# A change to a kernel

A Trainium2 kernel in raw Bass. Each change is traced through the code before it is run; then its result is given, and at the end why.

## The inputs

From the reference program:

~~~python
D_MODEL = 1024
BATCH = 1
SEQ = 256
DEPTH = 1
M_HEADS = 4
M_HEAD_DIM = 128
M_WIDTH = M_HEADS * M_HEAD_DIM
M_CONV = 4
M_CHUNK = 64
A_HEADS = 8
A_HEAD_DIM = 64
A_WIDTH = A_HEADS * A_HEAD_DIM
MOBA_BLOCK = 256
MOBA_TOPK = 3
Q_BLOCK = 64
ROPE_THETA = 10000.0
D_FF = ((8 * D_MODEL + 3 * 256 - 1) // (3 * 256)) * 256
N_MOD = 6
IN_SPLITS = (M_WIDTH, M_WIDTH, M_WIDTH, M_WIDTH, M_HEADS, M_HEADS, A_WIDTH, A_WIDTH, A_WIDTH, D_MODEL, D_MODEL)
D_IN = 4 * M_WIDTH + 2 * M_HEADS + 3 * A_WIDTH + 2 * D_MODEL
F_GATE_OFFSET = 4 * M_WIDTH + M_HEADS
RMS_EPS = 1e-6
POOL_WINDOWS = (2, 4, 8, 16)
N_POOL_GROUPS = len(POOL_WINDOWS)
POOL_GROUP_DIM = D_MODEL // 8
POOL_WIDTH = N_POOL_GROUPS * POOL_GROUP_DIM
SSD_WIDTH = D_MODEL
SSD_HEAD_DIM = 64
SSD_HEADS = SSD_WIDTH // SSD_HEAD_DIM
SSD_GROUPS = 2
HEADS_PER_GROUP = SSD_HEADS // SSD_GROUPS
SSD_STATE = 128
SSD_CONV = 4
SSD_CHUNK = 128
CONV_DIM = SSD_WIDTH + 2 * SSD_GROUPS * SSD_STATE
PEER_HEADS = 8
D_KEY = 256
def setup_inputs(seed=0):
    out = dict(first_inputs(seed))
    for name, value in second_inputs(seed + 1).items():
        if name != "x":
            out[name + "_2"] = value
    return out
def setup_inputs(seed=0):
    import zlib
    import numpy as np
    out = dict(_drawn_inputs(seed))
    spreads = {}
    factors = {'ada_b': 2.704,
     'norm1_g': 8.0,
     'norm2_g': 7.099,
     'conv_b': 64.0,
     'm_norm_g': 8.0,
     'norm_mix_2': 6.003,
     'norm_ffn_2': 22.064,
     'pool_b_2': 8.0,
     'pool_scale_2': 3.61,
     'conv_b_2': 21.836,
     'd_skip_2': 200.0,
     'ssd_norm_2': 36.118,
     'norm_final_2': 25.711}
    for name, (base, spread) in spreads.items():
        noise = np.random.default_rng([zlib.crc32(name.encode()), seed]).standard_normal(out[name].shape)
        drawn = base * np.exp(spread * noise) if base else spread * noise
        out[name] = jnp.asarray(drawn.astype(out[name].dtype))
    for name, factor in factors.items():
        out[name] = (out[name] * factor).astype(out[name].dtype)
    return out
~~~

## The kernel

This version passes the check below. Parts that the changes do not touch are left out, as marked.

~~~python
from contextlib import ExitStack, contextmanager
import concourse.bass as bass
from concourse import mybir
F32 = mybir.dt.float32
F32R = mybir.dt.float32r
I32 = mybir.dt.int32
U32 = mybir.dt.uint32
ALU = mybir.AluOpType
ACT = mybir.ActivationFunctionType
AX = mybir.AxisListType
P = 128
T = 256
NT = T // P
D = 1024
KC = D // P
MH, MD = 4, 128
# ... lines 17 to 22 left out
POOLS = (2, 4, 8, 16)
NPOOL = len(POOLS)
XBC = 12
MIXC = NPOOL + KC
Z2_Z, Z2_POOL = XBC, XBC + KC
QH, NK, TOPK = 8, 128, 16
EPS = 1e-6
# ... lines 30 to 39 left out
for _name, _width in (
    ("ada_b", 48), ("norm1", 8), ("norm2", 8), ("normf", 8), ("b_feat", Z_N), ("conv_w", 32), ("conv_b", 8),
    ("m_norm", 4), ("ada_b2", 48), ("norm_mix", 8), ("norm_ffn", 8), ("norm_final", 8), ("pool_b", 4),
    ("pool_scale", 4), ("conv_w2", 48), ("conv_b2", 12), ("d_skip", 8), ("ssd_norm", 8), ("b_i", 1), ("b_f", 1),
    ("dt_bias", 1), ("a_log", 1), ("inv_freq", 32),
):
    COLS[_name] = (sum(w for _, w in COLS.values()), _width)
NCOLS = sum(w for _, w in COLS.values())
STREAM = (("gates", 1), ("tok", 16), ("feat", 28), ("proj", 8), ("wout", 8), ("gateup", 44), ("down", 22),
          ("dt", 1), ("win2", 24), ("wout2", 12), ("query", 16), ("expert_down", 128), ("expert_up", 128))
UNITS = sum(n for _, n in STREAM)
# ... lines 51 to 57 stand in the diff
          ("xs_tok", 4), ("cb", 2), ("ssd", 8), ("pool", 4), ("wout2", 4), ("scores", 16), ("picksT", 3))
BANKS = 4
DVE_LOWERS = 128
DVE_FIRST = 61
DVE_LAST = 127
# ... lines 63 to 65 left out
def starts(stages):
    at, n = {}, 0
    for name, count in stages:
        at[name] = n
        n += count
    return at
A_AT, D_AT = starts(RING_A), starts(RING_D)
BESIDE_Z = {8: ("qkT", 0), 9: ("qkT", 2), 10: ("qkT", 4), 11: ("qkT", 6), 17: ("probsT", 0), 18: ("probsT", 2),
            19: ("probsT", 4), 20: ("probsT", 6), 21: ("attn", 0), 22: ("attn", 2)}
MIXER_BANKS = {}
for _u in range(2 * MH, Z_N):
    MIXER_BANKS["z", _u] = A_AT["mixers"] + len(MIXER_BANKS)
# ... lines 78 to 84 left out
class Count:
    def __init__(self):
        self.n = 0
        self.loop = None
    def value(self, back=0):
        return self.n - back if self.loop is None else self.loop + (self.n - back)
@contextmanager
def repeat(eng, times, per):
    before = {c: c.n for c in per}
# ... lines 94 to 100 left out
class Own:
    def __init__(self, eng, sem):
        self.eng, self.sem, self.count = eng, sem, Count()
    def __call__(self, ins):
        ins.then_inc(self.sem, 1)
        self.count.n += 1
        self.eng.wait_ge(self.sem, self.count.value())
class Fill:
    def __init__(self, pe, psum, ready, drained):
        self.pe, self.psum, self.ready, self.drained, self.count = pe, psum, ready, drained, Count()
    def bank(self):
        n = self.count.n
        self.count.n += 1
        assert n >= BANKS or self.count.loop is None
        if n >= BANKS:
            self.pe.wait_ge(self.drained, self.count.value(BANKS))
        return self.psum[:, n % BANKS, :]
    def full(self, ins):
        ins.then_inc(self.ready, 1)
class Empty:
    def __init__(self, eng, psum, ready, drained):
        self.eng, self.psum, self.ready, self.drained, self.count = eng, psum, ready, drained, Count()
    def bank(self):
        n = self.count.n
        self.count.n += 1
        self.eng.wait_ge(self.ready, self.count.value())
        return self.psum[:, n % BANKS, :]
    def free(self, ins, settle=False):
        ins.then_inc(self.drained, 1)
        if settle:
            self.eng.wait_ge(self.drained, self.count.value())
def two_mixers_program(nc, x, c, c_2, pos, cols_in, bias_tok, pool_w, keys, ada, ada2, gates, tok, feat, proj,
                       wout, gateup, down, dt, win2, wout2, query, expert_down, expert_up, out):
    with ExitStack() as ctx:
        def sb(name, shape, dt=F32):
            return ctx.enter_context(nc.sbuf_tensor(name, shape, dt))
        sems = {}
        def sem(name):
            if name not in sems:
                sems[name] = ctx.enter_context(nc.semaphore(name))
            return sems[name]
        psA = ctx.enter_context(nc.psum_tensor("psA", [P, BANKS, 512], F32))
# ... lines 143 to 148 left out
        RAW, HI, LO, X_AT, M_AT, H_AT, ARENA = 0, 4096, 6144, 8192, 10240, 12288, 16384
# ... lines 150 to 152 left out
        xT = at_place("xT", X_AT, KC * T)[:, :].rearrange("p (k t) -> p k t", t=T)
        mT = at_place("mT", M_AT, KC * T)[:, :].rearrange("p (k t) -> p k t", t=T)
# ... lines 155 to 158 left out
        ident = sb("ident", [P, P])
        ones = sb("ones", [P, P])
# ... lines 161 to 163 left out
        mods = sb("mods", [P, 2, 48])
        scale_cols = sb("scale_cols", [P, 2, KC])
        eps = sb("eps", [P, 1])
        late = sb("late", [P, 2304])
        taken = [0]
        def part(tensor, at, *shape):
            n = 1
            for s in shape:
                n *= s
            v = tensor[:, at:at + n]
            names = "abcd"[:len(shape)]
            if len(shape) > 1:
                v = v.rearrange(f"p ({' '.join(names)}) -> p {' '.join(names)}",
                                **{k: s for k, s in zip(names[1:], shape[1:])})
            return v
# ... lines 179 to 194 left out
        xn = temp(KC, T)
# ... lines 196 to 218 left out
        after = ADA_SLOTS * D + 2 * D
# ... lines 220 to 224 left out
        mixT = part(arena, at, MIXC, T)
# ... lines 226 to 232 left out
        xn2 = part(arena, at, KC, T)
# ... lines 234 to 247 left out
        mix_hi, mix_lo = split_in("mix", ADA_SLOTS * D + 4096, MIXC)
# ... lines 249 to 255 left out
        U = arena[:, :].rearrange("p (e t) -> p e t", t=T)
# ... lines 257 to 259 left out
        small = part(late, 2048, 256)
        m_cols = part(small, 0, 2, MH, NT)
        mx = part(small, 16, 16)
        nmx = part(small, 32, 16)
        sums = part(small, 48, 16)
        rsums = part(small, 64, 16)
# ... lines 266 to 274 stand in the diff
        iota_k = rms[:, P:2 * P]
        top_v = part(late, 0, NT * QH, TOPK)
        pick_a = part(late, 256, NT * QH, TOPK)
        pick_b = part(late, 512, NT * QH, TOPK)
        idx = part(late, 768, NT * QH, 2, TOPK)
# ... lines 280 to 287 left out
        pick_ab = part(rinv, 0, NT * QH, TOPK).bitcast(U32)
        pick_u = part(mask_st, 0, NT * QH, TOPK).bitcast(U32)
        GROUPS = 2
# ... lines 291 to 293 left out
        def col(name, j=0, n=1, parts=P):
            a, w = COLS[name]
            assert j + n <= w
            return cols[0:parts, a + j:a + j + n]
# ... lines 298 to 302 left out
        a_ready, a_drained = sem("a_ready"), sem("a_drained")
        d_ready, d_drained = sem("d_ready"), sem("d_drained")
        block = ctx.enter_context(nc.Block())
        @block.sync
        def _(sp):
            sp.dma_start(cols[:, :], cols_in[:, :]).then_inc(sem("cols_in"), 16)
            sp.dma_start(c_row[:, 0, :], c.broadcast_to([P, D])).then_inc(sem("c_in"), 16)
            units, adas = Count(), Count()
            def load(src):
                n = units.n
                units.n += 1
                if n >= SLOTS:
                    v = 2 * (n - SLOTS) + 2
                    sp.wait_ge(lo_ready, v if units.loop is None else units.loop * 2 + v)
                sp.dma_start(raw[:, n % SLOTS * 1024:(n % SLOTS + 1) * 1024], src).then_inc(raw_full[n % SLOTS], 16)
            def load_ada(src):
# ... lines 319 to 322 left out
                sp.dma_start(ada_ring[:, n % ADA_SLOTS, :], src).then_inc(ada_full[n % ADA_SLOTS], 16)
# ... lines 324 to 334 left out
            sp.dma_start(xT[:, :, :], x[:, :, :]).then_inc(sem("x_in"), 16)
# ... lines 336 to 344 left out
            sp.dma_start(c_row[:, 1, :], c_2.broadcast_to([P, D])).then_inc(sem("c_in"), 16)
# ... lines 346 to 367 left out
            sp.wait_ge(d_drained, D_AT["down"] + 4)
# ... lines 369 to 377 left out
            sp.wait_ge(sem("y_ready"), KC)
            sp.dma_start(out[:, :, :], mT[:, :, :]).then_inc(sem("out_stored"), 16)
            sp.wait_ge(sem("out_stored"), 16)
        @block.gpsimd
        def _(pool):
# ... lines 383 to 392 left out
            nc.gpsimd.memset(ones[:, :], 1.0).then_inc(sem("consts"), 1)
# ... lines 394 to 411 left out
        def _(act):
            A = Empty(act, psA, a_ready, a_drained)
# ... lines 414 to 418 left out
            halves = Count()
# ... lines 420 to 422 left out
            def split_half():
# ... lines 424 to 427 left out
                if n % 2 == 0:
                    at = 16 * (n // 8 + 1)
                    act.wait_ge(raw_full[n // 2 % SLOTS], at if halves.loop is None else halves.loop * 2 + at)
                nc.scalar.copy(w_hi[:, n % SLOTS * HALF:(n % SLOTS + 1) * HALF],
                               raw[:, n % 8 * HALF:(n % 8 + 1) * HALF]).then_inc(hi_ready, 1)
# ... lines 433 to 449 stand in the diff
                    nc.scalar.activation(h_hi[:, j, :], sq[:, j, :], ACT.Identity, bias=shifts[:, j:j + 1],
                                         scale=1.0).then_inc(sem("h_hi"), 1)
# ... lines 452 to 458 stand in the diff
                nc.scalar.activation(r_e[0:n, :], r_abs[0:n, :], ACT.Exp, scale=-1.0).then_inc(sem("row_exp"), 1)
                if k == 0:
                    split(1)
                act.wait_ge(sem("row_u"), k + 1)
# ... lines 463 to 468 left out
            nc.scalar.activation(r_e[0:MH, :], r_t[0:MH, :], ACT.Exp, scale=-1.0).then_inc(sem("exp_m"), 1)
# ... lines 470 to 476 left out
            for j in range(2 * MH):
# ... lines 478 to 481 left out
                nc.scalar.activation(b[:, T:2 * T], b[:, 0:T], ACT.Identity,
                                     bias=col("b_feat", j)).then_inc(sem("qk_biased"), 1)
            def m_silu(first):
                for j in range(first, first + 4):
                    act.wait_ge(d_drained, D_AT["qk"] + j + 1)
                    nc.scalar.activation(convT[:, j, :], convT[:, j, :], ACT.Silu,
                                         bias=col("conv_b", j)).then_inc(sem("m_qk"), 1)
            def softmax_exp(first):
                act.wait_ge(sem("nmx"), first // 4 + 1)
                for h in range(first, first + 2):
                    for t in range(NT):
                        p = probs[:, h, 0:P] if t == 0 else probs[:, h, P:3 * P]
                        k = h * NT + t
                        nc.scalar.activation(p, p, ACT.Exp, bias=nmx[:, k:k + 1], scale=AD ** -0.5,
                                             accum_out=sums[:, k:k + 1]).then_inc(sem("exps"), 1)
            def m_decay_exp(first):
                for h in range(first, first + 2):
                    act.wait_ge(sem("m_args"), h + 1)
                    for t in range(NT):
                        a = mw[:, h, 0:T] if t == 0 else mw[:, h, T:3 * P]
                        nc.scalar.activation(a, a, ACT.Exp, bias=m_cols[:, 0, h, t:t + 1]).then_inc(sem("m_w"), 1)
            def z_sigmoid(a, b):
                act.wait_ge(a_drained, MIXER_BANKS["z", b - 1] + 1)
                nc.scalar.activation(zT[:, a:b, :], zT[:, a:b, :], ACT.Sigmoid).then_inc(sem("sig_ready"), 1)
            def m_root():
                act.wait_ge(sem("m_ms"), 1)
                nc.scalar.activation(m_stat[:, 3, :], m_stat[:, 2, :], ACT.Sqrt, bias=eps[:, 0:1],
                                     scale=1.0 / MD).then_inc(sem("m_rms"), 1)
            def upper_y(j):
                nc.scalar.copy(y_hi[:, j, :], ymT[:, j, :] if j < MH else yaT[:, j - MH, :]).then_inc(sem("y_hi"), 1)
            beside = {10: lambda: m_silu(0), 11: lambda: m_silu(4), 12: lambda: softmax_exp(0),
# ... lines 513 to 515 left out
            for u in range(8, Z_N):
                split_half()
                A.free(nc.scalar.activation(zT[:, u, :], A.bank()[:, 0:T], ACT.Identity,
                                            bias=col("b_feat", u)))
                if u in BESIDE_Z:
                    step, first = BESIDE_Z[u]
                    for j in range(first, first + 2):
# ... lines 523 to 527 left out
                        else:
                            A.free(nc.scalar.copy(yaT[:, j, :], b[:, 0:T]))
                if u in beside:
                    beside[u]()
                if u == 24:
                    act.wait_ge(a_drained, MIXER_BANKS["attn", 3] + 1)
# ... lines 534 to 536 left out
            for j in range(MH):
                act.wait_ge(d_drained, D_AT["ymT"] + j + 1)
# ... lines 539 to 541 left out
            def upper_m(j):
                act.wait_ge(sem("merged"), j + 1)
                nc.scalar.copy(h_hi[:, j, :], mT[:, j, :]).then_inc(sem("m_hi"), 1)
            for j in range(KC):
                split(1)
                if j >= 1:
                    upper_m(j - 1)
# ... lines 549 to 555 stand in the diff
            def gate(j):
                split(2)
                A.free(nc.scalar.activation(fT[:, j, :], A.bank()[:, 0:T], ACT.Silu))
            next_stage()
            for j in range(2):
                gate(j)
            f_upper(0)
            with repeat(act, 5, {A.count: 4, halves: 16}) as i:
# ... lines 564 to 567 left out
            for at, n, src in ((0, T, mask_st[:, :]), (T, P, mask_st[:, 0:P])):
                nc.scalar.copy(mask_r[:, at:at + n], src).then_inc(sem("decay_consts"), 1)
            nc.scalar.copy(ident_r, ident[:, :]).then_inc(sem("decay_consts"), 1)
            for at in (0, P, 2 * P):
                nc.scalar.copy(u_rows[0:LOW_ROWS + SH, at:at + P],
                               mask_st[0:LOW_ROWS + SH, P:T]).then_inc(sem("decay_consts"), 1)
            next_stage()
# ... lines 575 to 582 stand in the diff
            nc.scalar.activation(a_col[0:SH, 0:1], col("a_log", parts=SH), ACT.Exp).then_inc(sem("a_exp"), 1)
            log1p_exp(1)
            def xbc_silu(j):
                act.wait_ge(d_drained, D_AT["xbc"] + j + 1)
                nc.scalar.activation(xbcT[:, j, :], xbcT[:, j, :], ACT.Silu,
                                     bias=col("conv_b2", j)).then_inc(sem("xbc"), 1)
# ... lines 589 to 598 left out
            for j in range(KC):
                if j < KC - 1:
                    split(1)
                A.free(nc.scalar.activation(z2T[:, Z2_Z + j, :], A.bank()[:, 0:T], ACT.Silu))
# ... lines 603 to 605 left out
            act.wait_ge(d_drained, D_AT["dt_cols"] + 1)
            for h in range(SH):
                if h % 2 == 0 and h // 2 < NPOOL:
                    A.free(nc.scalar.copy(z2T[:, Z2_POOL + h // 2, :], A.bank()[:, 0:T]))
                if h >= 4:
                    act.wait_ge(d_ready, D_AT["ssd"] + (h - 4) // 2 + 1)
                b = A.bank()
                nc.scalar.activation(ssd_w[:, h % 4, 0:T], b[:, 0:T], ACT.Exp, bias=s_cols[:, 0, 0, h:h + 1])
                A.free(nc.scalar.activation(ssd_w[:, h % 4, T:3 * P], b[:, T:3 * P], ACT.Exp,
                                            bias=s_cols[:, 0, 1, h:h + 1]))
                if h % 2 == 1 and h // 2 < NPOOL:
                    split(1)
            def upper_mix(j):
                nc.scalar.copy(mix_hi[:, j, :], mixT[:, j, :]).then_inc(sem("mix_hi"), 1)
            def upper_pool():
# ... lines 621 to 627 stand in the diff
                act.wait_ge(sem("ssd_normed"), j - NPOOL + 1)
                upper_mix(j)
# ... lines 630 to 636 stand in the diff
                b = A.bank()
                if j >= 4:
                    act.wait_ge(d_ready, D_AT["scores"] + j - 4 + 1)
                A.free(nc.scalar.copy(xn2[:, j % 4, :], b[:, 0:T]))
            act.wait_ge(d_drained, D_AT["scores"] + 2 * QH)
            next_stage()
            def activate(dst):
                split(1)
                A.free(nc.scalar.activation(dst, A.bank()[:, 0:T], ACT.Gelu))
            with repeat(act, EARLY // 4, {A.count: 4, halves: 8}) as i:
                for j in range(4):
                    activate(U[:, i * 4 + j, :])
                    nc.scalar.copy(U[:, i * 4 + (j + P - LATE), :], ones[:, :].unsqueeze(1).broadcast_to([P, 2, P]))
            with repeat(act, 2, {A.count: 4, halves: 8}) as i:
                for j in range(4):
                    activate(U[:, i * 4 + (j + EARLY), :])
            act.wait_ge(sem("gate_args"), 1)
            nc.scalar.activation(picked[:, 2, :], picked[:, 2, :], ACT.Exp).then_inc(sem("gate_exp"), 1)
            with repeat(act, (P - LATE - EARLY) // 4 - 2, {A.count: 4, halves: 8}) as i:
# ... lines 656 to 658 left out
            for j in range(P - LATE + EARLY, P, 2):
                nc.scalar.copy(arena[:, j * T:(j + 2) * T],
                               ones[:, :].unsqueeze(1).broadcast_to([P, 4, P])).then_inc(sem("last_ones"), 1)
# ... lines 662 to 665 left out
            with repeat(act, LATE // 4, {A.count: 4, halves: 8}):
                for j in range(4):
                    activate_late()
            def u_upper(j, slot):
                nc.scalar.copy(u_hi[:, slot, :], U[:, j, :]).then_inc(sem("u_hi"), 1)
# ... lines 671 to 675 left out
            act.wait_ge(a_drained, A_AT["experts"] + P)
            u_upper(0, 0)
            u_upper(1, 1)
            with repeat(act, (P - 4) // 4, {halves: 8}) as i:
                for j in range(4):
                    next_expert(i * 4 + (2 + j), (2 + j) % 4)
            for j in range(P - 2, P):
                next_expert(j, j % 4)
# ... lines 684 to 695 stand in the diff
            dve.wait_ge(sem("cols_in"), 16)
            ada_n = Count()
            def ada_block(which, j):
                n = ada_n.n
                ada_n.n += 1
                s = n % ADA_SLOTS
                at = 16 * (n // ADA_SLOTS + 1)
                dve.wait_ge(ada_full[s], at if ada_n.loop is None else ada_n.loop * 4 + at)
                V.scalar_tensor_tensor(out=ada_ring[:, s, :], in0=ada_ring[:, s, :], scalar=1.0,
                                       in1=c_row[:, which, :], op0=ALU.mult, op1=ALU.mult,
                                       accum_out=mods[:, which, bass.ds(j, 1)]).then_inc(ada_used, 1)
            lows = Count()
# ... lines 708 to 714 left out
                                    ALU.subtract).then_inc(lo_ready, 1)
            def ada_bias(which, lo, hi, bias, blocks):
                dve.wait_ge(ada_used, blocks)
                own(V.tensor_tensor(mods[:, which, lo * KC:hi * KC], mods[:, which, lo * KC:hi * KC],
                                    col(bias, lo * KC, (hi - lo) * KC), ALU.add))
# ... lines 720 to 739 stand in the diff
                        dve.wait_ge(sem("h_hi"), norm_modulated.n)
# ... lines 741 to 746 stand in the diff
            dve.wait_ge(sem("c_act"), 1)
# ... lines 748 to 754 stand in the diff
            gains(0, 0, 1, "norm1")
            norm_modulated("ssq1", xn, scale_cols[:, 0, :], mods[:, 0, 0:KC])
            own(V.memset(r_s[0:SH, :], 0.0))
            b = Dr.bank()
            V.tensor_scalar(r_i[0:MH, :], b[0:MH, 0:T], col("b_i", parts=MH), None, ALU.add)
            Dr.free(V.tensor_scalar(r_f[0:MH, :], b[32:32 + MH, 0:T], col("b_f", parts=MH), None, ALU.add),
                    settle=True)
            def log1p_exp(k, n, beside=None):
# ... lines 763 to 765 left out
                V.tensor_scalar(r_u[0:n, :], r_e[0:n, :], 1.0, None, ALU.add).then_inc(sem("row_u"), 1)
                if beside:
                    beside()
                dve.wait_ge(sem("row_u"), k + 1)
                own(V.tensor_scalar(r_t[0:n, :], r_u[0:n, :], -1.0, None, ALU.add))
                own(V.tensor_tensor(r_t[0:n, :], r_e[0:n, :], r_t[0:n, :], ALU.subtract))
                own(V.reciprocal(r_abs[0:n, :], r_u[0:n, :]))
# ... lines 773 to 782 left out
            V.tensor_tensor(r_t[R, :], r_abs[R, :], r_u[R, :], ALU.add).then_inc(sem("m_rows"), 1)
# ... lines 784 to 812 left out
            for t in range(NT):
# ... lines 814 to 821 left out
                V.tensor_tensor(halves[:, 1, :, :], turn[:, 0, 1, :, :], turn[:, 1, 0, :, :],
                                ALU.add).then_inc(sem("roped"), 1)
# ... lines 824 to 830 left out
            def conv_pair(j, dst, weights, at, biased=None):
# ... lines 832 to 838 left out
                for back in range(CONV):
                    for k in range(2):
# ... lines 841 to 843 left out
                        else:
                            dve.wait_ge(own.sem, own.count.value(1 if back < CONV - 1 else 1 - k))
                            ins = V.scalar_tensor_tensor(out=dst[:, j + k, back:T], in0=banks[k][:, 0:T - back],
# ... lines 847 to 860 left out
            dve.sem_inc(sem("m_cols"), 1)
# ... lines 862 to 873 left out
            for h in range(MH):
# ... lines 875 to 877 left out
                dve.sem_inc(sem("m_args"), 1)
# ... lines 879 to 903 left out
            dve.sem_inc(sem("m_ms"), 1)
# ... lines 905 to 913 left out
            dve.wait_ge(d_drained, D_AT["ymT"] + MH)
# ... lines 915 to 921 left out
            for j in range(KC):
                Dr.free(V.tensor_tensor(mT[:, j, :], Dr.bank()[:, 0:T], zT[:, Z_GA + j, :], ALU.mult))
                Dr.free(V.tensor_tensor(xn[:, j, :], Dr.bank()[:, 0:T], zT[:, Z_GB + j, :], ALU.mult), settle=True)
                V.tensor_tensor(mT[:, j, :], mT[:, j, :], xn[:, j, :], ALU.add).then_inc(sem("merged"), 1)
# ... lines 926 to 930 left out
            def residual(j, bank, gate_col):
                return V.scalar_tensor_tensor(out=xT[:, j, :], in0=bank, scalar=gate_col[:, j:j + 1],
                                              in1=xT[:, j, :], op0=ALU.mult, op1=ALU.add)
            def residual_all(gate_col):
                for k in range(BANKS):
                    b = Dr.bank()
                    residual(2 * k, b[:, 0:T], gate_col)
                    Dr.free(residual(2 * k + 1, b[:, T:2 * T], gate_col), settle=True)
            for j in range(KC):
                if j == 4:
                    ada_bias(0, 3, 5, "ada_b", 40)
                    gains(0, 1, 4, "norm2")
                Dr.free(residual(j, Dr.bank()[:, 0:T], mods[:, 0, 2 * KC:3 * KC]), settle=True)
                if j == KC - 2:
                    lows.n = 2 * DVE_FIRST
                    dve.wait_ge(lo_ready, lows.n)
# ... lines 947 to 952 stand in the diff
            def up_chunk(j, behind=True):
                b = Dr.bank()
                dve.wait_ge(a_drained, j + (A_AT["gate"] + 1))
                Dr.free(V.tensor_tensor(fT[:, j, :], b[:, 0:T], fT[:, j, :], ALU.mult))
# ... lines 957 to 967 left out
            V.tensor_tensor(picks_r, ident[:, 0:SH], ident[:, LOW_ROWS:LOW_ROWS + SH],
                            ALU.add).then_inc(sem("decay_consts"), 1)
            for j in range(20):
                if j < 18:
                    ada_block(*((0, j + 40) if j < 8 else (1, j + 22)))
# ... lines 973 to 985 stand in the diff
                    settle=True)
            log1p_exp(1, SH, lambda: conv_pair(0, xbcT, "conv_w2", 0))
            own(V.scalar_tensor_tensor(out=r_i[S, :], in0=r_f[S, :], scalar=0.0, in1=r_l[S, :],
                                       op0=ALU.max, op1=ALU.add))
# ... lines 990 to 992 left out
            V.tensor_tensor_scan(r_u[S, :], r_t[S, :], r_s[S, :], 0.0, ALU.add, ALU.add).then_inc(sem("dt_rows"), 1)
# ... lines 994 to 1002 left out
            own(V.tensor_tensor_scan(inv_t[:, 1, :], inv_t[:, 0, :], inv_t[:, 0, :], 0.0, ALU.add, ALU.max))
# ... lines 1004 to 1018 left out
            def ssd_weights(j):
                g = j // (KC // SG)
                dve.wait_ge(a_drained, decay_bank(2 * j + 1) + 1)
# ... lines 1022 to 1024 left out
            def ssd_out(j):
                Dr.free(V.scalar_tensor_tensor(out=mixT[:, NPOOL + j, :], in0=xbcT[:, j, :], scalar=col("d_skip", j),
                                               in1=Dr.bank()[:, 0:T], op0=ALU.mult, op1=ALU.add), settle=True)
                V.tensor_tensor(mixT[:, NPOOL + j, :], mixT[:, NPOOL + j, :], z2T[:, Z2_Z + j, :],
                                ALU.mult).then_inc(sem("ssd_y"), 1)
            bufs = [pool_a, pool_b]
            def pool_sums(g):
                if g == 0:
                    dve.wait_ge(a_drained, pool_bank(NPOOL - 1) + 1)
# ... lines 1034 to 1055 left out
            for g in range(NPOOL):
                Dr.free(V.tensor_scalar(mixT[:, g, :], Dr.bank()[:, 0:T], col("pool_b", g), col("pool_scale", g),
                                        ALU.add, ALU.mult))
            def lower_mix(j):
                dve.wait_ge(sem("mix_hi"), j + 1)
# ... lines 1061 to 1074 stand in the diff
                Dr.free(V.tensor_copy(scores[:, :, j, :], Dr.bank()[:, 0:NT * NK].rearrange("p (t n) -> p t n", t=NT)),
                        settle=j == 2 * QH - 1)
                if j % 2 == 0:
                    ada_block(1, j // 2 + 40)
            ada_bias(1, 5, 6, "ada_b2", 96)
            own(V.tensor_tensor_scan(iota_k, ones[:, :], mask_ts[:, 0:P], -1.0, ALU.add, ALU.max))
            def step(fn):
                for t in range(NT):
                    dve.wait_ge(own.sem, own.count.value(1))
                    dve.sem_inc(sem("top_steps"), 1)
                    fn(t).then_inc(own.sem, 1)
                    own.count.n += 1
            def top16(vals, ids, src, spare):
                step(lambda t: V.max(vals(t)[:, 0:8], src(t)))
                step(lambda t: V.max_index(ids(t)[:, 0:8], vals(t)[:, 0:8], src(t)))
                step(lambda t: V.match_replace(spare(t), vals(t)[:, 0:8], src(t), LOWEST))
# ... lines 1091 to 1093 left out
            with repeat(dve, QH, {own.count: NT * 20}) as h:
# ... lines 1095 to 1106 left out
            dve.wait_ge(own.sem, own.count.value())
# ... lines 1108 to 1130 left out
            def one_hots(t):
# ... lines 1132 to 1135 left out
                first, second = hot[:, n % GROUPS, 0, :, :], hot[:, n % GROUPS, 1, :, :]
# ... lines 1137 to 1150 left out
            def multiply_late(j):
# ... lines 1152 to 1155 left out
                V.tensor_tensor(U[:, j, :], b[:, T:2 * T], U[:, j, :], ALU.mult).then_inc(a_drained, 1)
                dve.wait_ge(a_drained, late_n.value() + (A_AT["experts"] + P - LATE))
            one_hots(0)
            dve.wait_ge(a_drained, A_AT["experts"] + P - LATE)
# ... lines 1160 to 1176 left out
            def u_lower(j, slot, n):
                dve.wait_ge(sem("u_hi"), n)
                lower(u_lo[:, slot, :], U[:, j, :], u_hi[:, slot, :], "u_lo")
# ... lines 1180 to 1189 left out
            for h in range(2):
                dve.wait_ge(sem("y_banks"), 2 * h + 2)
                V.tensor_copy(y_tok[:, 1, h * HALF:(h + 1) * HALF], psA[:, 2 * h + 1, :]).then_inc(sem("y_second"), 1)
            for k in range(BANKS):
                dve.wait_ge(sem("y_turned"), k + 1)
# ... lines 1195 to 1202 stand in the diff
            Dr = Fill(pe, psD, d_ready, d_drained)
            mm = nc.tensor.matmul
            halves = Count()
            norms = Count()
            def half():
# ... lines 1208 to 1215 left out
            def stage_ends():
                pe.drain().then_inc(half_used, 1)
            def product(o, w, m, start, stop, opens=False):
                first = mm(o, w[0], m[0], start=start, stop=False, skip_group_check=True)
                if opens:
# ... lines 1221 to 1234 stand in the diff
                        pe.wait_ge(*ready(first + k))
                    done = product(b[:, 0:T], [part_[:, k * P:(k + 1) * P] for part_ in w],
                                   [part_[:, first + k, :] for part_ in rhs],
                                   start=first + k == 0, stop=last and k == 3, opens=k == 0)
                return done
            def unit(R, rhs, ready=None, beside=None):
                b = R.bank()
                for h in range(2):
                    done = half_blocks(b, half(), rhs, 4 * h, h == 1, ready)
                    if h == 1:
                        R.full(done)
                    if beside:
                        beside(h)
            def columns(R, n, rhs, second=None, ends=True, ready=None):
                per = 4 if second is None else 8
                turns, rest = divmod(n, per)
                def body(count, ready=None):
                    for j in range(count):
                        unit(R if second is None or j % 2 == 0 else second, rhs, ready if j == 0 else None)
                if R.count.n < BANKS or ready:
# ... lines 1255 to 1275 left out
            def row_blocks(n, rhs, ready, behind_first=None):
                banks = [Dr.bank() for _ in range(BANKS)]
                def one(k, first=False, last=False):
                    pe.wait_ge(*ready(k))
# ... lines 1280 to 1324 left out
            def attn_scores(h):
                pe.wait_ge(a_drained, MIXER_BANKS["qkT", 2 * (h // 2) + 1] + 1)
# ... lines 1327 to 1347 left out
            def attn_out(pr):
                b = A.bank()
                for z in range(2):
                    h = 2 * pr + z
                    pe.wait_ge(a_drained, MIXER_BANKS["probsT", h] + 1)
# ... lines 1353 to 1358 left out
            def m_out(h):
                pe.wait_ge(d_drained, D_AT["m_scores"] + h + 1)
# ... lines 1361 to 1374 left out
            for u in range(8, Z_N):
# ... lines 1376 to 1378 left out
                if u in BESIDE_Z:
                    step, first = BESIDE_Z[u]
                    for j in range(2):
                        in_ring_a[step](first + j)
                if u in in_ring_d:
                    step, first = in_ring_d[u]
                    for j in range(2):
                        step(first + j)
            stage_ends()
            with repeat(pe, 2, {halves: 8, Dr.count: 8}):
                for _ in range(8):
                    b = Dr.bank()
                    y = [part_[:, _ % 2 * 4:_ % 2 * 4 + 4, :] for part_ in (y_hi, y_lo)]
                    ready = (lambda k: (sem("y_lo"), 4 + k + 1)) if _ == 0 else None
                    Dr.full(half_blocks(b, half(), y, 0, True, ready))
            stage_ends()
            columns(Dr, 8, h_parts, ready=lambda k: (sem("m_lo"), k + 1))
# ... lines 1396 to 1403 stand in the diff
            def dt_cols():
                pe.wait_ge(sem("dt_rows"), 1)
                b = Dr.bank()
                for k, src in ((0, r_u), (1, r_i)):
                    for t in range(NT):
                        at = (k * NT + t) * SH
                        last = nc.tensor.transpose(b[:, at:at + SH], src[0:SH, t * P:(t + 1) * P],
                                                   ident[0:SH, 0:SH])
                Dr.full(last)
            def turn_xs(j):
# ... lines 1414 to 1416 left out
                for k in range(4):
                    last = nc.tensor.transpose(b[:, k * P:(k + 1) * P], xbcT[:, side * 4 + k, t * P:(t + 1) * P],
                                               ident[:, :])
                Dr.full(last)
# ... lines 1421 to 1433 left out
            def ssd_decay(h):
# ... lines 1435 to 1439 left out
            def ssd_pair(j):
                pe.wait_ge(sem("ssd_w"), j + 1)
                b = Dr.bank()
                for z in range(2):
# ... lines 1444 to 1446 left out
                    mm(o[:, 0:T], xs_tok[:, 0, h * SP:(h + 1) * SP], w[:, 0:T], start=True, stop=False,
                       skip_group_check=True)
                    last = mm(o[:, P:T], xs_tok[:, 1, h * SP:(h + 1) * SP], w[:, T:3 * P], start=False, stop=True,
                              skip_group_check=True)
                Dr.full(last)
            pe.wait_ge(sem("decay_consts"), 7)
            pe.wait_ge(sem("u_lower"), 2)
            for j in range(KC + 1):
                if j < NPOOL:
                    unit(A, h_parts)
                    if j == NPOOL - 1:
                        stage_ends()
# ... lines 1459 to 1464 stand in the diff
            for g in range(NPOOL):
                pe.wait_ge(sem("pooled"), g + 1)
                b = Dr.bank()
                Dr.full(mm(b[:, 0:T], pool_wt[:, g, :], (pool_b, pool_a)[g % 2][:, g, 16:PADDED],
                           start=True, stop=True))
            row_blocks(MIXC, (mix_hi, mix_lo), lambda k: (sem("mix_lo"), k + 1), lambda: ssq(xn2))
            ssq(xn2)
            pe.wait_ge(sem("keys_in"), 16)
            def key_scores(j):
                pe.wait_ge(a_drained, A_AT["query"] + j + 1)
                b = Dr.bank()
                for t in range(NT):
                    last = mm(b[:, t * NK:(t + 1) * NK], xn2[:, j % 4, t * P:(t + 1) * P], keysT[:, j, :],
                              start=True, stop=True)
                Dr.full(last)
# ... lines 1480 to 1494 left out
            def spread(_):
# ... lines 1496 to 1502 left out
                pe.wait_ge(sem("one_hots"), at if groups.loop is None else groups.loop * (GROUP + 1) + at)
# ... lines 1504 to 1515 left out
            pe.wait_ge(a_drained, A_AT["experts"] + P)
# ... lines 1517 to 1542 left out
def kernel(**inputs):
# ... lines 1544 to 1555 left out
        for src, to in at:
# ... lines 1557 to 1567 left out
    down = a["expert_down_2"][0].reshape(P, P, KC, P)
    down = np.ascontiguousarray(down.transpose(1, 3, 2, 0)).reshape(P, P, D)
# ... lines 1570 to 1585 left out
    for name, (at, width) in COLS.items():
# ... lines 1587 to 1619 left out
~~~

## The check

Each version is built for the chip and then run in the instruction-level simulator with its race detector on. The run must end, and the outputs must be finite and agree with the reference within bounds. A version can fail by a data race, a semaphore race, a deadlock, NaN or inf, wrong values, a read of memory that it has not written, or a refusal by the build. The simulator fills memory that was never written with NaN and refuses most reads of bytes that still belong to an earlier tile.

## Change 1, to the kernel above

~~~diff
--- before.py
+++ after.py
@@ -51,7 +51,7 @@
 SLOTS = 4
 HALF = 512
 RING_A = (("ssq1", 1), ("mixers", 40), ("ssq2", 1), ("gate", 22),
-          ("ssqf", 1), ("ssq_mix", 1), ("win2_z", 8), ("ssd_decay", 20), ("ssq_ssd", 1), ("ssq_ffn", 1), ("query", 16),
+          ("ssq_both", 1), ("win2_z", 8), ("ssd_decay", 20), ("x_scale", 1), ("ssq_ssd", 1), ("ssq_ffn", 1), ("query", 16),
           ("experts", 128), ("ssq_final", 1))
 RING_D = (("gates", 1), ("tok", 8), ("qk", 8), ("gate_cols", 1), ("attn_scores", 8), ("m_decay", 4), ("m_scores", 4),
           ("m_out", 4), ("ymT", 4), ("proj", 16), ("wout", 8), ("up", 22), ("down", 4), ("dt", 1), ("xbc", 12), ("dt_cols", 1),
@@ -266,9 +266,15 @@
         m_stat = part(small, 80, 5, NT * MH)
         s_cols = part(small, 128, 2, NT, SH)
         a_col = part(small, 192, 2)
+        both_w = part(small, 208, KC, 2)
+        roots = part(small, 224, 2, NT)
+        inverses = part(small, 228, 2, NT)
+        eps_both = part(small, 232, 1)
         posf = part(small, 200, 2)
         rinv = sb("rinv", [P, T])
         rms = sb("rms", [P, T])
+        inv_diag = rms[:, :].rearrange("p (t n) -> p t n", t=NT)
+        x_diag = rinv[:, :].rearrange("p (t n) -> p t n", t=NT)
         pos_i = sb("pos_i", [P, NT], I32)
         scores = part(arena, 28672, NT, 2 * QH, NK)
         eq = part(arena, 28672, TOPK, NT * QH, TOPK)
@@ -433,17 +439,27 @@
             def split(n_units=1):
                 for _ in range(2 * n_units):
                     split_half()
-            def root(src, sq, width, ready, beside=None):
+            def squares(src, sq, ready):
                 for k in range(KC // 2):
                     act.wait_ge(*ready(k))
-                    nc.scalar.activation(sq[:, 2 * k:2 * k + 2, :], src[:, 2 * k:2 * k + 2, :],
-                                         ACT.Square).then_inc(sem("sq_ready"), 1)
-                if beside:
-                    beside()
-                b = A.bank()
-                A.free(nc.scalar.activation(rms[:, :], b[:, 0:T], ACT.Sqrt, bias=eps[:, 0:1], scale=1.0 / width))
-            def norm_modulated(sq, shifts, ready):
-                root(xT[:, :, :], sq, D, ready)
+                    nc.scalar.activation(sq[:, 2 * k:2 * k + 2, :], src[:, 2 * k:2 * k + 2, :], ACT.Square,
+                                         scale=D ** -0.5).then_inc(sem("sq_ready"), 1)
+            def roots_of(name):
+                A.count.n += 1
+                act.wait_ge(a_ready, A_AT[name] + 1)
+                b = psA[:, A_AT[name] % BANKS, :]
+                if name == "ssq_both":
+                    sums = b[:, 0:2 * NT].rearrange("p (t c) -> p c t", c=2)
+                    nc.scalar.activation(roots[:, 1, :], sums[:, 1, :], ACT.Sqrt,
+                                         bias=eps_both).then_inc(sem("roots"), 1)
+                    nc.scalar.activation(roots[:, 0, :], sums[:, 0, :], ACT.Sqrt,
+                                         bias=eps[:, 0:1]).then_inc(sem("x_roots"), 1)
+                else:
+                    nc.scalar.activation(roots[:, 0, :], b[:, 0:NT], ACT.Sqrt,
+                                         bias=eps[:, 0:1]).then_inc(sem("roots"), 1)
+            def norm_modulated(name, sq, shifts, ready):
+                squares(xT[:, :, :], sq, ready)
+                roots_of(name)
                 for j in range(KC):
                     norm_modulated.n += 1
                     act.wait_ge(sem("xn_ready"), norm_modulated.n)
@@ -452,7 +468,7 @@
             norm_modulated.n = 0
             split(1)
             act.wait_ge(sem("eps_set"), 1)
-            norm_modulated(xn, mods[:, 0, 0:KC], lambda k: (sem("x_in"), 16))
+            norm_modulated("ssq1", xn, mods[:, 0, 0:KC], lambda k: (sem("x_in"), 16))
             def log1p_exp(k):
                 n = MH if k == 0 else SH
                 act.wait_ge(sem("row_abs"), k + 1)
@@ -549,7 +565,7 @@
             upper_m(KC - 1)
             next_stage()
             split(8)
-            norm_modulated(xn, mods[:, 0, 3 * KC:4 * KC], lambda k: (d_drained, D_AT["wout"] + 2 * k + 2))
+            norm_modulated("ssq2", xn, mods[:, 0, 3 * KC:4 * KC], lambda k: (d_drained, D_AT["wout"] + 2 * k + 2))
             def f_upper(j):
                 act.wait_ge(d_drained, j + (D_AT["up"] + 1))
                 nc.scalar.copy(f_hi[:, j, :], fT[:, j, :]).then_inc(sem("f_hi"), 1)
@@ -575,8 +591,7 @@
             with repeat(act, 5, {halves: 8}):
                 split(4)
             split(2)
-            root(xT[:, :, :], xn2, D, lambda k: (d_drained, D_AT["down"] + k + 1))
-            norm_modulated(xn2, mods[:, 1, 0:KC], lambda k: (sem("x_normed"), 2 * k + 2))
+            norm_modulated("ssq_both", xn2, mods[:, 1, 0:KC], lambda k: (d_drained, D_AT["down"] + k + 1))
             next_stage()
             split(1)
             next_stage()
@@ -621,7 +636,10 @@
                 for j in range(NPOOL):
                     act.wait_ge(d_drained, D_AT["pool"] + j + 1)
                     upper_mix(j)
-            root(mixT[:, NPOOL:MIXC, :], xn2, D, lambda k: (sem("ssd_y"), 2 * k + 2), upper_pool)
+            A.count.n += 1
+            squares(mixT[:, NPOOL:MIXC, :], xn2, lambda k: (sem("ssd_y"), 2 * k + 2))
+            upper_pool()
+            roots_of("ssq_ssd")
             next_stage()
             split(2)
             for j in range(NPOOL, MIXC):
@@ -630,7 +648,7 @@
                 if j in (5, 7, 9):
                     split(1)
             split(7)
-            norm_modulated(xn2, mods[:, 1, 3 * KC:4 * KC], lambda k: (d_drained, D_AT["wout2"] + k + 1))
+            norm_modulated("ssq_ffn", xn2, mods[:, 1, 3 * KC:4 * KC], lambda k: (d_drained, D_AT["wout2"] + k + 1))
             next_stage()
             for j in range(2 * QH):
                 split(1)
@@ -684,12 +702,14 @@
             for h in range(2):
                 act.wait_ge(sem("y_banks"), 2 * h + 1)
                 nc.scalar.copy(y_tok[:, 0, h * HALF:(h + 1) * HALF], psA[:, 2 * h, :]).then_inc(sem("y_first"), 1)
-            root(xT[:, :, :], U[:, 0:KC, :], D, lambda k: (sem("x_final"), k + 1))
+            squares(xT[:, :, :], U[:, 0:KC, :], lambda k: (sem("x_final"), k + 1))
+            roots_of("ssq_final")
         @block.vector
         def _(dve):
             Dr = Empty(dve, psD, d_ready, d_drained)
             own = Own(dve, sem("dve_own"))
             V = nc.vector
+            own(V.memset(eps_both, EPS * EPS))
             V.memset(eps[:, :], EPS).then_inc(sem("eps_set"), 1)
             own(V.memset(v_ext[:, :, :, MD:MD + 1], 1.0))
             dve.wait_ge(sem("consts"), 1)
@@ -720,20 +740,31 @@
             def gains(which, k, vec, name):
                 own(V.scalar_tensor_tensor(out=scale_cols[:, k, :], in0=mods[:, which, vec * KC:(vec + 1) * KC],
                                            scalar=1.0, in1=col(name, 0, KC), op0=ALU.add, op1=ALU.mult))
+            norms = Count()
+            def diagonal(dst, root_cols, inverse_cols, signal):
+                own(V.reciprocal(inverse_cols, root_cols))
+                for t in range(NT):
+                    V.tensor_scalar(dst[:, t, :], ident[:, :], inverse_cols[:, t:t + 1], None,
+                                    ALU.mult).then_inc(sem(signal), 1)
             def inverse_root(name):
-                dve.wait_ge(a_drained, A_AT[name] + 1)
-                own(V.reciprocal(rinv[:, :], rms[:, :]))
-            def scaled(dst, src, gain, signal):
+                which = 1 if name == "ssq_both" else 0
+                norms.n += 1
+                dve.wait_ge(sem("roots"), norms.n)
+                diagonal(inv_diag, roots[:, which, :], inverses[:, which, :], "inv_diag")
+                dve.wait_ge(sem("inv_rows"), norms.n)
+                return psA[:, A_AT[name] % BANKS, T:2 * T]
+            def scaled(dst, src, gain, inverse, signal, first=0):
                 for j in range(KC):
                     V.scalar_tensor_tensor(out=dst[:, j, :], in0=src[:, j, :], scalar=gain[:, j:j + 1],
-                                           in1=rinv[:, :], op0=ALU.mult, op1=ALU.mult).then_inc(sem(signal), 1)
+                                           in1=inverse, op0=ALU.mult, op1=ALU.mult).then_inc(sem(signal), 1)
+                dve.wait_ge(sem(signal), first + KC)
+                dve.sem_inc(a_drained, 1)
             def norm_modulated(name, xn_, gain, shift):
-                if name != "ssq1":
-                    inverse_root(name)
+                inverse = inverse_root(name) if name != "ssq1" else inverse_1
                 for j in range(KC + 1):
                     if j < KC:
                         V.scalar_tensor_tensor(out=xn_[:, j, :], in0=xT[:, j, :], scalar=gain[:, j:j + 1],
-                                               in1=rinv[:, :], op0=ALU.mult,
+                                               in1=inverse, op0=ALU.mult,
                                                op1=ALU.mult).then_inc(sem("xn_ready"), 1)
                     if j >= 1:
                         norm_modulated.n += 1
@@ -741,6 +772,7 @@
                         V.scalar_tensor_tensor(out=h_lo[:, j - 1, :], in0=xn_[:, j - 1, :],
                                                scalar=shift[:, j - 1:j], in1=h_hi[:, j - 1, :].bitcast(F32),
                                                op0=ALU.add, op1=ALU.subtract).then_inc(sem("h_lo"), 1)
+                dve.sem_inc(a_drained, 1)
             norm_modulated.n = 0
             def lower(dst, src, upper, signal):
                 V.tensor_tensor(dst, src, upper.bitcast(F32), ALU.subtract).then_inc(sem(signal), 1)
@@ -748,7 +780,7 @@
             with repeat(dve, 3, {ada_n: 4}) as i:
                 for j in range(4):
                     ada_block(0, i * 4 + j)
-            inverse_root("ssq1")
+            inverse_1 = inverse_root("ssq1")
             for j in range(12, 16):
                 ada_block(0, j)
             ada_bias(0, 0, 2, "ada_b", 16)
@@ -947,6 +979,10 @@
                     lower_weights()
             lower_weights()
             norm_modulated("ssq2", xn, scale_cols[:, 1, :], mods[:, 0, 3 * KC:4 * KC])
+            both = both_w.rearrange("p k c -> p c k")
+            own(V.memset(both[:, 0, :], 1.0))
+            own(V.tensor_tensor(both[:, 1, :], col("normf", 0, KC), col("normf", 0, KC), ALU.mult))
+            V.tensor_scalar(both[:, 1, :], both[:, 1, :], EPS, None, ALU.add).then_inc(sem("both_w"), 1)
             def f_lower(j):
                 dve.wait_ge(sem("f_hi"), j + 1)
                 lower(f_lo[:, j, :], fT[:, j, :], f_hi[:, j, :], "f_lo")
@@ -973,13 +1009,13 @@
                 lower_weights()
             ada_bias(0, 5, 6, "ada_b", 78)
             ada_bias(1, 0, 5, "ada_b2", 88)
+            gains(1, 0, 1, "norm_mix")
+            own(V.tensor_tensor(scale_cols[:, 0, :], scale_cols[:, 0, :], col("normf", 0, KC), ALU.mult))
+            gains(1, 1, 4, "norm_ffn")
             residual_all(mods[:, 0, 5 * KC:6 * KC])
-            inverse_root("ssqf")
-            scaled(xT, xT, col("normf", 0, KC), "x_normed")
-            dve.wait_ge(sem("x_normed"), KC)
-            gains(1, 0, 1, "norm_mix")
-            norm_modulated("ssq_mix", xn2, scale_cols[:, 0, :], mods[:, 1, 0:KC])
-            gains(1, 1, 4, "norm_ffn")
+            norm_modulated("ssq_both", xn2, scale_cols[:, 0, :], mods[:, 1, 0:KC])
+            dve.wait_ge(sem("x_roots"), 1)
+            diagonal(x_diag, roots[:, 0, :], inverses[:, 0, :], "x_diag")
             S = slice(0, SH)
             own(V.memset(r_s[S, :], 0.0))
             Dr.free(V.tensor_scalar(r_f[S, :], Dr.bank()[S, 0:T], col("dt_bias", parts=SH), None, ALU.add),
@@ -1061,14 +1097,18 @@
                 lower(mix_lo[:, j, :], mixT[:, j, :], mix_hi[:, j, :], "mix_lo")
             for j in range(NPOOL):
                 lower_mix(j)
-            inverse_root("ssq_ssd")
+            inverse = inverse_root("ssq_ssd")
             for j in range(KC + 1):
                 if j < KC:
                     y = mixT[:, NPOOL + j, :]
-                    V.scalar_tensor_tensor(out=y, in0=y, scalar=col("ssd_norm", j), in1=rinv[:, :], op0=ALU.mult,
+                    V.scalar_tensor_tensor(out=y, in0=y, scalar=col("ssd_norm", j), in1=inverse, op0=ALU.mult,
                                            op1=ALU.mult).then_inc(sem("ssd_normed"), 1)
                 if j >= 1:
                     lower_mix(NPOOL + j - 1)
+            dve.wait_ge(sem("ssd_normed"), KC)
+            dve.sem_inc(a_drained, 1)
+            dve.wait_ge(a_ready, A_AT["x_scale"] + 1)
+            scaled(xT, xT, col("normf", 0, KC), psA[:, A_AT["x_scale"] % BANKS, 0:T], "x_normed")
             residual_all(mods[:, 1, 2 * KC:3 * KC])
             norm_modulated("ssq_ffn", xn2, scale_cols[:, 1, :], mods[:, 1, 3 * KC:4 * KC])
             for j in range(2 * QH):
@@ -1195,8 +1235,7 @@
                 b = psD[:, k, :]
                 residual(2 * k, b[:, 0:T], mods[:, 1, 5 * KC:6 * KC])
                 residual(2 * k + 1, b[:, T:2 * T], mods[:, 1, 5 * KC:6 * KC]).then_inc(sem("x_final"), 1)
-            inverse_root("ssq_final")
-            scaled(mT, xT, col("norm_final", 0, KC), "y_ready")
+            scaled(mT, xT, col("norm_final", 0, KC), inverse_root("ssq_final"), "y_ready")
         @block.tensor
         def _(pe):
             A = Fill(pe, psA, a_ready, a_drained)
@@ -1221,14 +1260,25 @@
                     begun(first)
                 mm(o, w[0], m[1], start=False, stop=False, skip_group_check=True)
                 return mm(o, w[1], m[0], start=False, stop=stop, skip_group_check=True)
-            def ssq(src):
+            def inverse_rows(o, diag, signal, n):
+                for t in range(NT):
+                    pe.wait_ge(sem(signal), n + t + 1)
+                    last = mm(o[:, t * P:(t + 1) * P], ones[:, :], diag[:, t, :], start=True, stop=True)
+                return last
+            def ssq(src, weights=None):
                 b = A.bank()
+                n = 1 if weights is None else 2
                 for j in range(KC):
                     if j % 2 == 0:
                         norms.n += 1
                         pe.wait_ge(sem("sq_ready"), norms.n)
-                    last = mm(b[:, 0:T], ones[:, :], src[:, j, :], start=j == 0, stop=j == KC - 1)
+                    for t in range(NT):
+                        last = mm(b[:, t * n:(t + 1) * n], src[:, j, t * P:(t + 1) * P],
+                                  ones[:, 0:1] if weights is None else weights[:, j, :],
+                                  start=j == 0, stop=j == KC - 1, skip_group_check=True)
                 A.full(last)
+                inverse_rows(b[:, T:2 * T], inv_diag, "inv_diag",
+                             NT * (norms.n // (KC // 2) - 1)).then_inc(sem("inv_rows"), 1)
             def half_blocks(b, w, rhs, first, last, ready=None):
                 for k in range(4):
                     if ready is not None:
@@ -1396,8 +1446,8 @@
             ssq(xn)
             columns(A, 44, h_parts, Dr, ready=lambda k: (sem("h_lo"), KC + k + 1))
             row_blocks(FC, (f_hi, f_lo), lambda k: (sem("f_lo"), k + 1))
-            ssq(xn2)
-            ssq(xn2)
+            pe.wait_ge(sem("both_w"), 1)
+            ssq(xn2, both_w)
             unit(Dr, h_parts, lambda k: (sem("h_lo"), 2 * KC + k + 1))
             stage_ends()
             columns(Dr, XBC, h_parts, ends=False)
@@ -1459,6 +1509,8 @@
                 if j < KC:
                     ssd_decay(2 * j)
                     ssd_decay(2 * j + 1)
+                if j == KC - 1:
+                    A.full(inverse_rows(A.bank(), x_diag, "x_diag", 0))
                 if j >= 1:
                     ssd_pair(j - 1)
             pe.wait_ge(sem("pool_w_in"), 16)
~~~

### Trace

1. The diff in order.
 - RING_A: "ssqf" and "ssq_mix" become "ssq_both", and "x_scale" is added after "ssd_decay".
 - `small`: both_w at 208..223, roots at 224..227, inverses at 228..231, eps_both at 232. inv_diag aliases rms and x_diag aliases rinv.
 - Scalar: `root` becomes `squares` (scale D**-0.5) and `roots_of`, on semaphores roots and x_roots. ACT no longer frees the norm banks.
 - Vector: memset of eps_both, `diagonal`, `inverse_root` returning a PSUM view, `scaled`, and `sem_inc(a_drained)`. both_w is built and the gains move.
 - Vector, ssd part: the inverse is read from psA, then the x_scale bank scales xT.
 - Tensor: `inverse_rows`, and a new `ssq` with tokens on the output partitions. `ssq(xn2, both_w)` replaces two calls, and the x_scale bank is filled at j == KC - 1.

2. Ring counts. The old ring had 1+1 entries for ssqf and ssq_mix; the new one has 1 for ssq_both plus 1 for x_scale. On PE, pool gives 4 banks and ssd_decay 16, so 20, and `A.full(inverse_rows(A.bank(), x_diag, "x_diag", 0))` comes after `ssd_decay(15)`, giving index A_AT["x_scale"]. ACT advances with `A.count.n += 1` once for x_scale and once inside `roots_of("ssq_ssd")`. The indices agree.

3. Places in `small`. a_col ends at 194, posf is 200..201, both_w 208..223, roots 224..227, inverses 228..231, eps_both 232, out of 256. These do not overlap. `own(V.memset(eps_both, ...))` waits for itself before eps_set is issued, and ACT waits for eps_set, so the bias is written before its read. What else uses the tail of `late` is left out.

4. The algebra of the fused norm. With r² = ms + eps, the second mean square plus eps, multiplied by r², is Σx²g²/D + eps·ms + eps². The weights g² + EPS and the bias EPS² give that. `scale=D ** -0.5` inside Square yields x²/D, as needed. scale_cols[:, 0] is also multiplied by normf. The formula is right.

5. inv_diag handshake. The first ssq has norms.n = 4, so the base is 2·(1−1) = 0 and PE waits for 1 and 2. The second has norms.n = 8, base 2, waits 3 and 4; the sixth has norms.n = 24, base 10, waits 11 and 12. DVE adds two per norm. DVE waits for inv_rows = norms.n before going on, so the next diagonal cannot overwrite one still being read. No cycle: PE fills sums, ACT makes roots, DVE makes the diagonal, PE writes rows, DVE reads them.

6. Operands. The matmul in `inverse_rows` contracts ones [128,128] with a diagonal [128,128] into 128 columns, so each output row holds all 128 inverses. Cols 256..511 of the bank fit 2 KiB. DVE takes in0 from SBUF and in1 from PSUM, one PSUM tensor input, which the Trainium skill's PSUM page permits. These are legal.

7. Is xT safe until it is scaled? The mixer no longer normalises xT at ssq_both; `scaled` does it before `residual_all(mods[:, 1, 2 * KC:3 * KC])` and waits for x_normed = 8. x_diag is complete after x_roots. DVE waits for a_ready at x_scale + 1 before the read. The data chain closes there.

8. Bank sharing at ssq_both. ACT issues the read for roots[:, 1], incrementing roots, then the read for roots[:, 0], incrementing x_roots. PE writes columns 256..511 of that same bank after inv_diag, which hangs on roots only. Does anything order PE behind the x_roots read? No printed wait does. The bytes are disjoint (cols 0..3 against 256..511). In time, ACT's second tiny read follows directly, while PE needs a reciprocal, its own wait, and a [128,128] tensor_scalar first. This is a possible bank conflict, not one that every schedule meets.

9. a_drained now gets increments from DVE for the norm and x_scale banks too. At ssq2 (index 41), DVE does `dve.sem_inc(a_drained, 1)` just after issuing the last h_lo, while ACT's free of gate 0 needs PE to have that h_lo. PE's wait for gate 3 is for 42. The last h_hi wait shows xn's reads of PSUM are finished before the bank is released. The count's two sources are only loosely ordered; a remote suspicion.

10. The accumulation in `ssq`. For weights None, n = 1:
 `last = mm(b[:, t * n:(t + 1) * n], src[:, j, ...], ones[:, 0:1], start=j == 0, stop=j == KC - 1, skip_group_check=True)` with j outer and t inner.
 - j=0, t=0: start=True, writes col 0, bit of col 0 set on all four quadrants.
 - j=0, t=1: start=True, writes col 1 of the same bank, same 128 partitions.
 - j=1, t=0: start=False on col 0.
 Does the second start leave col 0's bit alone? The Trainium skill's PSUM page says a first_mm matmul clears the bits of the whole 2 KiB bank over the written quadrants, and that a second group's first_mm makes the first group's next matmul overwrite. M is 128, so all quadrants are hit. Col 0's bit is clear at j=1.

11. Following it on. At j=1, t=0 the product overwrites col 0, so chunk 0's sum is gone; the bit is set again. At j=4, t=0 it adds; at j=7 it adds and stops. Col 0 holds chunks 1..7, and col 1 holds chunks 0..7 because no start follows its own. With both_w, n = 2: cols 0..1 lose chunk 0 and cols 2..3 are whole. `skip_group_check=True` does not remove the clearing. Later starts in `inverse_rows` clear bits but keep data, and both its groups are single matmuls, so those rows are sound.

12. Size of the error. Tokens 0..127 get about 7/8 of the mean square, so the inverse root is about sqrt(8/7) ≈ 1.07 too large, in every norm. The final one enters directly: `scaled(mT, xT, col("norm_final"...), inverse_root("ssq_final"), "y_ready")`. Half the output tokens are off by roughly 7 percent, finite, with no NaN, since col 0 is still a positive sum.

13. Weighing. The lost chunk is certain on every schedule and reaches the output directly. The shared bank in step 8 depends on timing or on how strictly the bank is judged; step 9 is weaker. The forecast is finite wrong values, with a race as the second possibility.

Verdict before the run: it gives wrong values (chance of passing: 4 in 100).

### Result

The version failed with a data race.

~~~text
PsumBankConflict: PSUM bank conflict (core 0): PE WRITE(psA) and the earlier Activation READ(psA) both use PSUM bank 0, partitions 0-31, and nothing orders them: the earlier instruction is Activation instruction #447 and engine PE is only synchronized with Activation instructions through #446.
Prior Instruction I-2045 : ACT Activation out=[dt.float32@late_set+2272:[[2304, 128], [1, 2]]] in=[dt.float32@psA_set:[[2048, 128], [2, 2]], dt.float32@eps_set:[[1, 128], [1, 1]], 1, 0] func=ActivationFunctionType.Sqrt  update:S[x_roots]++1
Current Instruction I-8616 :  PE Matmult wait:S[inv_diag]>=5 out=[dt.float32@psA_set+256:[[2048, 128], [1, 128]]] in=[dt.float32@rms_set:[[256, 128], [1, 128]], dt.float32@ones_set:[[128, 128], [1, 128]]] start_tensor_calc=True stop_tensor_calc=True tile_size=(128, 128) tile_position=(0, 0) 
~~~

## Trying a fix

Step 8 found it: #447 is the `x_roots` read of bank 0, while `inv_diag` at 5 orders PE only behind #446, the `roots` read. Vector must await `x_roots` before making the diagonal. Step 10's bank clearing in `ssq` is mended too, by finishing one token chunk first.

~~~diff
--- before.py
+++ after.py
@@ -751,4 +751,6 @@
                 norms.n += 1
                 dve.wait_ge(sem("roots"), norms.n)
+                if which == 1:
+                    dve.wait_ge(sem("x_roots"), 1)
                 diagonal(inv_diag, roots[:, which, :], inverses[:, which, :], "inv_diag")
                 dve.wait_ge(sem("inv_rows"), norms.n)
@@ -1015,5 +1017,4 @@
             residual_all(mods[:, 0, 5 * KC:6 * KC])
             norm_modulated("ssq_both", xn2, scale_cols[:, 0, :], mods[:, 1, 0:KC])
-            dve.wait_ge(sem("x_roots"), 1)
             diagonal(x_diag, roots[:, 0, :], inverses[:, 0, :], "x_diag")
             S = slice(0, SH)
@@ -1269,9 +1270,9 @@
                 b = A.bank()
                 n = 1 if weights is None else 2
-                for j in range(KC):
-                    if j % 2 == 0:
-                        norms.n += 1
-                        pe.wait_ge(sem("sq_ready"), norms.n)
-                    for t in range(NT):
+                for t in range(NT):
+                    for j in range(KC):
+                        if t == 0 and j % 2 == 0:
+                            norms.n += 1
+                            pe.wait_ge(sem("sq_ready"), norms.n)
                         last = mm(b[:, t * n:(t + 1) * n], src[:, j, t * P:(t + 1) * P],
                                   ones[:, 0:1] if weights is None else weights[:, j, :],
~~~

Both Activation reads now precede Vector's diagonal, and PE's `inv_diag` wait follows that, so the bank is ordered. Activation awaits nothing new, so no cycle arises. In `ssq` the second start comes after chunk 0 is complete, and clearing bits keeps its data; `norms.n` still gains four per norm. What remains is the mixed increments of `a_drained`, the out-of-order release of `x_scale`, and left-out users of `rinv` and `small`. Chance of passing: 66 in 100.

The patched version passed the check.

The run confirms that the patched version, not run on a chip, passes the check. Waiting for `x_roots` before `diagonal` cures the bank fault. The hunk in `ssq` was not tested alone, so its need is not proven by a run. With it, all of token chunk 1's products follow the last `sq_ready` wait. Issuing the `x_roots` activation before the `roots` one in `roots_of` would order the bank too.

## Why change 1 failed

The rule is the Trainium skill's on its PSUM page: accesses by two engines have to be kept apart by bank × quadrant, not by address, so disjoint columns do not help. Before the change each norm bank had one Activation read, whose `A.free` incremented `a_drained`, and PE wrote that bank again only for a bank four places later, behind a wait on `a_drained`. The change lets PE write the bank again before it is freed.

The second fault falls under the same page's zero-region rule: a start clears the written-bits of the whole bank over the written quadrants but keeps the data. The old `ssq` summed all 256 tokens in one group with one start. With two interleaved groups in one bank and the same quadrants, one group's start must not fall between the other's products.

On a chip the PSUM page makes simultaneous accesses a collision with wrong reads. PE's write comes only after the DVE reciprocal and a scaling, while the second Sqrt directly follows the first, so an actual overlap looks unlikely but is excluded by nothing. Not run.

The trace in hindsight. Step 8 found the exact pair: "No printed wait does." It then let the likely time between the accesses count, and called the conflict "possible". Step 13 ranked it below the lost sum because it "depends on timing". The missing order is the same on every schedule, and the check includes a race detector, which stopped at this pair before any output was compared. Both should have been named as certain faults, with the race as the one reported.

Steps 10 and 11 stand by the PSUM page: the start at j=0, t=1 clears col 0's bit, so the product of j=0 is lost from the sums of tokens 0..127. No run compared outputs with that second fault in place. The roughly 7 percent in step 12 was not measured.

Step 7 says x_diag "is complete after x_roots", which is loose: `x_roots` only lets DVE start it, and PE's wait on `x_diag` covers completion.

To carry over. When one engine reads a bank with two instructions and another engine then writes the same quadrants of it, check that what the writer waits for comes after both reads; a missing order is a certain race finding here even where columns are disjoint and the timing looks generous.
